# A change to a kernel

A Trainium2 kernel in Tile. Each change is traced through the code before it is run; then its result is given, and at the end why.

## The inputs

From the reference program:

~~~python
D_MODEL = 2048
BATCH = 1
SEQ = 512
DEPTH = 1
N_MIXERS = 4
PLE_DIM = 256
EPS = 1e-6
BLOCK = 128
SWA_HEADS = 32
SWA_KV_HEADS = 4
SWA_HEAD_DIM = 64
SWA_GROUP = SWA_HEADS // SWA_KV_HEADS
SWA_WIDTH = SWA_HEADS * SWA_HEAD_DIM
SWA_KV_WIDTH = SWA_KV_HEADS * SWA_HEAD_DIM
WINDOW = 128
REL_BUCKETS = 32
REL_MAX_DIST = 128
CONV_WIDTH = D_MODEL
CONV_TAPS = 3
SSM_WIDTH = D_MODEL
SSM_GROUP = 16
SSM_STATE = 64
SSM_GROUPS = SSM_WIDTH // SSM_GROUP
DT_MIN = 1e-3
DT_MAX = 1e-1
FOX_HEADS = 32
FOX_HEAD_DIM = 64
FOX_WIDTH = FOX_HEADS * FOX_HEAD_DIM
kernel_name = 'hybrid_swa_conv_s5_fox_trunk'
~~~

The reference program's inputs, by name, type and shape:

~~~text
x: float32 [1, 512, 2048]
p: float32 [1, 1, 512, 256]
norm_g: float32 [1, 2048]
final_g: float32 [2048]
rel_bias: float32 [32, 32]
swa_w_in: float32 [1, 2048, 4608]
swa_w_out: float32 [1, 2048, 2048]
swa_sinks: float32 [1, 32]
conv_w_in: float32 [0, 2048, 8192]
conv_kernel: float32 [0, 3, 2048]
conv_w_out: float32 [0, 2048, 2048]
ssm_w_in: float32 [0, 2048, 4096]
ssm_lam_re: float32 [0, 128, 64]
ssm_lam_im: float32 [0, 128, 64]
ssm_log_dt: float32 [0, 128]
ssm_b_re: float32 [0, 128, 64, 16]
ssm_b_im: float32 [0, 128, 64, 16]
ssm_c_re: float32 [0, 128, 16, 64]
ssm_c_im: float32 [0, 128, 16, 64]
ssm_d: float32 [0, 2048]
ssm_w_glu: float32 [0, 2048, 4096]
ssm_b_glu: float32 [0, 4096]
ssm_w_out: float32 [0, 2048, 2048]
fox_w_in: float32 [0, 2048, 8192]
fox_w_fg: float32 [0, 2048, 32]
fox_b_fg: float32 [0, 32]
fox_w_out: float32 [0, 2048, 2048]
ple_proj: float32 [1, 256, 2048]
ple_norm: float32 [1, 2048]
ple_gate: float32 [1, 2048, 2048]
~~~

## The kernel

This version passes the check below. Parts that the changes do not touch are left out, as marked.

~~~python
from contextlib import ExitStack
from functools import partial as partial_of
import numpy as np
import concourse.bass as bass
import concourse.tile as tile
from concourse import mybir
from concourse.masks import make_identity
from concourse._compat import with_exitstack
F32 = mybir.dt.float32
F32R = mybir.dt.float32r
AF = mybir.ActivationFunctionType
ALU = mybir.AluOpType
AX = mybir.AxisListType
PSUM = bass.MemoryType.PSUM
D = 2048
S = 512
P = 128
KC = D // P
NB = S // P
HEADS = 32
KVH = 4
HD = 64
PAIRS = HEADS // 2
TWOS = PAIRS // 2
HB = P // 2
UNITS = S // HB
QB = P // 4
KEYS = P + QB
BUCKETS = 32
MAX_DIST = 128
WINDOW = 128
PLE = 256
EPS = 1e-6
MASKED = -3.0e38
TOEP = 384
WARM = 37
PAD = 48
def bucket_of(dist):
    exact = BUCKETS // 2
    d = np.maximum(dist, 1).astype(np.float32)
    large = exact + (
        np.log(d / exact) / np.log(MAX_DIST / exact) * (BUCKETS - exact)
    ).astype(np.int32)
    large = np.minimum(large, BUCKETS - 1)
    return np.where(dist < exact, dist, large).astype(np.int32)
@with_exitstack
def trunk_kernel(ctx: ExitStack, tc: tile.TileContext, a: dict):
    nc = tc.nc
    def pool(name, bufs=1, **kw):
        return ctx.enter_context(tc.tile_pool(name=name, bufs=bufs, **kw))
    ctx.enter_context(tc.manual_schedule(engines={mybir.EngineType.PE, mybir.EngineType.SP}))
# ... lines 52 to 54 left out
    others = {"s": banks_s.enter_context(tc.tile_pool(name="psum_s", bufs=2, space=PSUM))}
    const.tile([P, PAD], F32, name="pad")
    pn = const.tile([P, KC], F32, name="pn")
    whole = pool("whole", bufs=4)
    wpool = pool("wpool", bufs=3)
    acts = pool("acts", bufs=KC // 2)
    mid = ExitStack()
    more = mid.enter_context(tc.tile_pool(name="more", bufs=KC // 2))
    def quarter(name):
        return whole.tile([P, 4, S], F32, tag="quarter", name=name)
    def bank(name, tag):
        return others.get(tag, psum).tile([P, 512], F32, tag=tag, name=name)
    WE = 1024
    class Weights:
        def __init__(self, ahead):
            self.srcs, self.ahead, self.raw, self.made = [], ahead, [], []
        def add(self, src):
            self.srcs.append(src)
        def load(self, upto):
            for i in range(len(self.raw), upto):
                self.raw.append(wpool.tile([P, WE], F32, tag="wraw", name=f"wraw{i}"))
                nc.sync.dma_start(self.raw[i], self.srcs[i])
        def _make(self, i):
            self.load(i + 1)
            raw = self.raw[i]
            hi = wpool.tile([P, WE], F32R, tag="whi", name=f"whi{i}")
            lo = wpool.tile([P, WE], F32R, tag="wlo", name=f"wlo{i}")
            nc.scalar.copy(hi, raw)
            nc.vector.tensor_sub(lo, raw, hi.bitcast(F32))
            self.made.append(tuple(t.rearrange("p (k c) -> p k c", k=8) for t in (hi, lo)))
        def get(self, i):
            while len(self.made) <= min(i + self.ahead, len(self.srcs) - 1):
                self._make(len(self.made))
            return self.made[i]
    W = Weights(ahead=2)
    def mm3(ps, sh, sl, mh, ml, first, last, more=False):
        nc.tensor.matmul(ps, sh, mh, start=first, stop=False, skip_group_check=more)
        nc.tensor.matmul(ps, sh, ml, start=False, stop=False, skip_group_check=more)
        nc.tensor.matmul(ps, sl, mh, start=False, stop=last, skip_group_check=more)
    sinkb = const.tile([P, TWOS], F32, name="sinkb")
    ident = const.tile([P, P], F32, name="ident")
    make_identity(nc, ident)
    warm = const.tile([P, 1], F32, name="warm")
    nc.vector.memset(warm, 1.0)
    nc.scalar.activation(warm, warm, AF.Sqrt)
    ones = nc.const_aps.tensor(1.0, [P, P], mybir.dt.bfloat16)
    warm_ps = bank("warm_ps", "p")
    for _ in range(WARM):
        nc.tensor.matmul(warm_ps[:, :P], ones, ones, start=True, stop=True)
    xh, xl = [], []
    q_ps = {t: bank(f"qps{t}", "p") for t in range(2)}
    kt_ps = [bank(f"ktps{t}", "s") for t in range(2)]
    v_ps = [bank(f"vps{t}", "ttoo"[t]) for t in range(NB)]
    rstd1 = const.tile([P, NB], F32, name="rstd1")
    ssq1 = const.tile([P, NB], F32, name="ssq1")
    def run(gen):
        for _ in gen:
            pass
    def rsqrt_mean(out, ssq, n, nm):
        w = out.shape[-1]
        ms = const.tile([P, w], F32, name=f"ms_{nm}")
        rt = const.tile([P, w], F32, name=f"rt_{nm}")
        y = const.tile([P, w], F32, name=f"y_{nm}")
        t = const.tile([P, w], F32, name=f"t_{nm}")
        nc.vector.tensor_scalar(ms, ssq, 1.0 / n, EPS, op0=ALU.mult, op1=ALU.add)
        nc.scalar.activation(rt, ms, AF.Sqrt)
        yield
        nc.vector.reciprocal(y, rt)
        nc.vector.tensor_mul(t, y, y)
        nc.vector.tensor_mul(t, t, ms)
        nc.vector.tensor_scalar(t, t, -0.5, 1.5, op0=ALU.mult, op1=ALU.add)
        nc.vector.tensor_mul(out, y, t)
    q_at = {int(0.5 + 3.516 * (c // 2)) - 2 + c % 2: c for c in range(2, PAIRS)}
    kinds, g = [], 0
    for m in range(2 * PAIRS - 2):
        if m in q_at:
            kinds.append(("q", q_at[m]))
        else:
            kinds.append(("g", g))
            g += 1
    for kind, c in kinds:
        for n in range(2):
            W.add(a["w_gate_in" if kind == "g" else "w_q"][c][:, n * WE : (n + 1) * WE])
    kvq = mid.enter_context(tc.tile_pool(name="kvq", bufs=1))
    rb = kvq.tile([P, S], F32, name="rb")
    pre = ExitStack()
    start_pool = pre.enter_context(tc.tile_pool(name="start", bufs=3))
    for k in range(KC):
        both = start_pool.tile([P, 2, 768], F32R, tag="w0s", name=f"w0s{k}")
        wh, wl = both[:, 0], both[:, 1]
        xg = start_pool.tile([P, S + 1], F32, tag="xr", name=f"xr{k}")
        nc.sync.dma_start(xg, a["xT"][k * P : (k + 1) * P, :])
        xr, g1 = xg[:, :S], xg[:, S:]
        w0 = start_pool.tile([P, 768], F32, tag="w0", name=f"w0_{k}")
# ... lines 149 to 152 left out
        h = room.tile([P, S], F32R, tag="ah", name=f"xh{k}")
        l = room.tile([P, S], F32R, tag="al", name=f"xl{k}")
# ... lines 155 to 192 left out
        if k == 9:
            run(rsqrt_mean(rstd1, ssq1, D, "r1"))
            rdram = tc.dram_tile([NB, P], F32, name="rdram")
            nc.gpsimd.dma_start(rdram.rearrange("t p -> p t"), rstd1)
            nc.gpsimd.dma_start(rb, rdram.rearrange("t p -> (t p)").partition_broadcast(P))
        if k == 10:
            for h in range(4):
                nc.sync.dma_start(sinkb[QB * h : QB * h + QB], a["sinks"][h].partition_broadcast(QB))
            nc.sync.dma_start(pn, a["ple_norm"])
    W.load(3)
    W.get(0)
    Q = {}
    def evac_q(c, ps):
        d, u = divmod(c, 2)
        if u == 0:
            Q[d] = kvq.tile([P, S // QB, 4, QB], F32R, tag="q", name=f"q{d}", bufs=2)
        nc.vector.scalar_tensor_tensor(out=ps, in0=ps, scalar=HD ** -0.5, in1=rb, op0=ALU.mult, op1=ALU.mult)
        halves = slice(0, 64), slice(64, 128)
        for e in range(2):
            src = ps[halves[e]].rearrange("p (s q) -> p s q", q=QB)
            hi, lo = Q[d][halves[e], :, 2 * u + e], Q[d][halves[1 - e], :, 2 * u + e]
            nc.scalar.copy(hi, src)
            nc.vector.tensor_sub(lo, src, hi.bitcast(F32))
    seam = ExitStack()
    seam.enter_context(
        tc.manual_schedule(engines={getattr(mybir.EngineType, v) for v in ("PE", "SP", "DVE", "Activation")})
    )
    for c in range(2):
        evac_q(c, q_ps[c])
    kt = [kvq.tile([P, S], F32, name=f"kt{t}") for t in range(2)]
    K = {}
    def make_key(h):
        t, e = divmod(h, 2)
        k = K[h] = kvq.tile([P, 2, S], F32R, tag="k", name=f"k{h}", bufs=2)
        same = slice(64 * e, 64 * e + 64)
        for o in (slice(0, 64), slice(64, 128)):
            nc.scalar.copy(k[o, 0], kt[t][same])
        for o in (slice(0, 64), slice(64, 128)):
            nc.vector.tensor_sub(k[o, 1], kt[t][same], k[same, 0].bitcast(F32))
    heads = lambda v: v.rearrange("p (h d) -> p h d", h=KVH)
    V = [kvq.tile([P, KVH, 2, HD], F32R, name=f"V{t}") for t in range(NB)]
    def split(dst, v):
        nc.scalar.copy(dst[:, :, 0, :], heads(v))
        nc.vector.tensor_sub(dst[:, :, 1, :], heads(v), dst[:, :, 0, :].bitcast(F32))
    nc.vector.tensor_mul(kt[0], kt_ps[0], rb)
    make_key(0)
    nc.vector.tensor_mul(kt[1], kt_ps[1], rb)
    full = quarter("values").rearrange("p k (t c) -> p (k t) c", t=2)
    values = [full[:, t] for t in range(NB)]
    for t in range(NB):
        nc.vector.tensor_scalar_mul(values[t], v_ps[t][:, :256], rstd1[:, t : t + 1])
        nc.vector.scalar_tensor_tensor(
            out=values[t], in0=v_ps[t][:, 256:], scalar=rstd1[:, t : t + 1], in1=values[t], op0=ALU.mult, op1=ALU.add
        )
    split(V[0], values[0])
    seam.close()
    misc = quarter("misc")
    relb, tvec = misc[:HEADS, 1, :BUCKETS], misc[:HEADS, 2, :TOEP]
    nc.gpsimd.dma_start(relb, a["rel"])
    nc.gpsimd.memset(tvec, MASKED)
    exact = BUCKETS // 2
    bk = bucket_of(np.arange(WINDOW))
    nc.gpsimd.tensor_copy(tvec[:, P - 1 : P - 1 + exact], relb[:, :exact])
    for b in range(exact, BUCKETS):
        d = np.nonzero(bk == b)[0]
        if len(d):
            lo, n = P - 1 + int(d.min()), len(d)
            nc.gpsimd.tensor_copy(tvec[:, lo : lo + n], relb[:, b : b + 1].to_broadcast([HEADS, n]))
    tdram = tc.dram_tile([HEADS, TOEP], F32, name="tdram")
    nc.gpsimd.dma_start(tdram, tvec)
    pre.close()
    banks_s.close()
    spsum = mid.enter_context(tc.tile_pool(name="psum_w", bufs=1, space=PSUM))
    apool = mid.enter_context(tc.tile_pool(name="attn", bufs=1, reuse_waits="tile"))
    U, T, PT, O, gates, biases = {}, {}, {}, {}, {}, {}
    DV = apool.tile([P, NB - 1, 2, KVH * 2 * HD], F32R, name="DV")
    apool.tile([P, 8], F32, name="pad2")
    diffs = {}
    def make_diff(n):
        if n == 1:
            diffs["all"] = quarter("diffs").rearrange("p k t -> p (k t)")
        w = KVH * HD
        v = values[0] if n == 3 else diffs["all"][:, 3 * S + (n - 1) * w : 3 * S + n * w]
        lower, upper = slice(0, HB), slice(HB, P)
        nc.gpsimd.tensor_sub(v[lower], values[n][lower], values[n - 1][lower])
        nc.gpsimd.tensor_sub(v[upper], values[n - 1][upper], values[n][upper])
        dst = diffs["all"][:, (n - 1) * S : n * S].bitcast(F32R)
        split(dst.rearrange("p (h l d) -> p h l d", h=KVH, l=2), v)
    def spread_diff(n):
        src = diffs["all"][:, (n - 1) * S : n * S]
        for b in range(2):
            for o in range(2):
                nc.sync.dma_start(DV[HB * o : HB * o + HB, n - 1, b].bitcast(F32), src[HB * b : HB * b + HB])
    def first_chores(i):
        if i == 0:
            for n in range(1, NB):
                make_diff(n)
        if 1 <= i < NB:
            split(V[i], values[i])
            spread_diff(i)
    def load_bias(d):
        biases[d] = apool.tile([P, KEYS], F32, tag="bias", name=f"bias{d}", bufs=2)
        for h in range(4):
            src = bass.AP(
                tensor=tdram.tensor, offset=tdram.offset + (4 * d + h) * TOEP + P - QB, ap=[[1, QB], [1, KEYS]]
            )
            nc.sync.dma_start(biases[d][QB * h : QB * h + QB], src)
    def scores(i):
        d, g = divmod(i, UNITS)
        if g == 4 and d + 1 < TWOS:
            load_bias(d + 1)
        key = K[d // 2]
        s_ps = spsum.tile([P, 2, S], F32, tag="w", name=f"s{i}")
        number = [min(2 * g + u + 1, 5) * QB for u in range(2)]
        for u in range(2):
            first, n = max(2 * g + u - 4, 0) * QB, number[u]
            st = Q[d][:, 2 * g + u].rearrange("p h q -> p (h q)")
            nc.tensor.matmul(s_ps[:, u, : 2 * n], st, key[:, :, first : first + n], start=True, stop=True)
        W = KEYS + 2
        t = apool.tile([P, 2, W], F32, tag="t", name=f"t{i}", bufs=3)
        at = t[:, 0, 0:1]
        def two(of, stride, n):
            return bass.AP(tensor=at.tensor, offset=at.offset + of, ap=[at.ap[0], [stride, 2], [1, n]])
        late = QB if g >= 2 else 0
        seen = [t[:, 0, 0 : P + 1], t[:, 1, 1 + late : P + 2 + late] if late else t[:, 1, 0 : P + 1]]
        both = two(0, W + 1 + late if late else W, P + 1)
        pr = [t[:, u, 1 + late * u : 1 + late * u + P] for u in range(2)]
        nc.gpsimd.tensor_copy(two(0, W + W - 1 if late else W, 1), sinkb[:, d : d + 1].unsqueeze(1).to_broadcast([P, 2, 1]))
        bias = biases[d][:, ::-1]
        if g < 2:
            for u, n in enumerate(number):
                if n < P:
                    nc.gpsimd.memset(t[:, u, 1 + n : 1 + P], MASKED)
                nc.vector.tensor_add(t[:, u, 1 : 1 + n], s_ps[:, u, :n], bias[:, KEYS - n :])
            for u, n in enumerate(number):
                nc.vector.tensor_add(t[:, u, 1 : 1 + n], s_ps[:, u, n : 2 * n], t[:, u, 1 : 1 + n])
        else:
            x = t[:, :, 1 : 1 + KEYS]
            nc.vector.tensor_add(x, s_ps[:, :, :KEYS], bias.unsqueeze(1).to_broadcast([P, 2, KEYS]))
            nc.vector.tensor_add(x, s_ps[:, :, KEYS : 2 * KEYS], x)
            nc.vector.tensor_max(two(1, W + P, QB), t[:, :, 1 : 1 + QB], t[:, :, 1 + P : 1 + KEYS])
        sm = apool.tile([P, 24], F32, tag="sm", name=f"sm{i}", bufs=4)
        nc.vector.tensor_reduce(sm[:, 0:2], both, axis=AX.X, op=ALU.max, negate=True)
        for u in range(2):
            su = seen[u]
            nc.scalar.activation(su, su, AF.Exp, bias=sm[:, u : u + 1], accum_out=sm[:, 2 + u : 3 + u])
        nc.vector.reciprocal(sm[:, 4:6], sm[:, 2:4])
        T[i] = apool.tile([P, 2, P], F32, tag="pr", name=f"pr{i}", bufs=3)
        for u in range(2):
            out, src = T[i][:, u], pr[u]
            if late and (g + u) % 2:
                out = out.rearrange("p (h k) -> p h k", h=2)[:, ::-1]
                src = src.rearrange("p (h k) -> p h k", h=2)
            nc.scalar.mul(out, src, sm[:, 4 + u : 5 + u])
    def turn(i):
        d, g = divmod(i, UNITS)
        pr = T.pop(i)
        pt = bank(f"pt{i}", "t")[:, :256]
        for u in range(2):
            nc.tensor.transpose(pt[:, u * P : (u + 1) * P], pr[:, u, :], ident)
        r = apool.tile([P, 2, 256], F32R, tag="r", name=f"r{i}", bufs=2)
        rh, rl = (r[:, l].rearrange("p (h u q) -> p u h q", h=4, u=2) for l in range(2))
        src = pt.rearrange("p (u h q) -> p u h q", u=2, h=4)
        nc.scalar.copy(rh, src)
        nc.vector.tensor_sub(rl, src, rh.bitcast(F32))
        own = None
        if g >= 2:
            own = apool.tile([P, 2, 256], F32R, tag="own", name=f"own{i}", bufs=2)
            rows = slice(0, P) if g % 2 else slice(0, HB)
            flat = lambda v: v[rows].rearrange("p l (u q) -> p (l u) q", q=HB)
            sign = -1 if g % 2 else 1
            nc.gpsimd.affine_select(
                out=flat(own), in_=flat(r).bitcast(F32), pattern=[[0, 8], [sign, HB]], compare_op=ALU.is_ge, fill=0.0,
                base=-HB - 1 if g % 2 else 0, channel_multiplier=-sign,
            )
            here, there = slice(HB, P), slice(0, HB)
            if g % 2 == 0:
                here, there = there, here
            nc.scalar.copy(own[there, 0], own[here, 1].bitcast(F32))
        PT[i] = (r, own)
    def weigh(i):
        d, g = divmod(i, UNITS)
        n, b = divmod(g, 2)
        kv = d // 2
        r, own = PT.pop(i)
        if g == 0:
            U[d] = apool.tile([P, 2, S], F32, tag="u", name=f"u{d}", bufs=3)
        if b == 0:
            O[d] = bank(f"o{i}", "o").rearrange("p (b u e q) -> p b u e q", b=2, u=2, e=2)
        ops = O[d]
        out = ops[:, b].rearrange("p u e q -> p (u e q)")
        first = V[0 if n == 0 else n - 1 + b][:, kv]
        for low in range(2):
            nc.tensor.matmul(out, first, r[:, low], start=low == 0, stop=own is None and low == 1)
        if own is not None:
            nc.tensor.matmul(
                out, DV[:, n - 1, b, kv * 2 * HD : (kv + 1) * 2 * HD], own[:, 0], start=False, stop=True
            )
        if b:
            tmp = apool.tile([P, 2, 2, HB], F32, tag="tmp", name=f"tmp{i}", bufs=1)
            dst = U[d][:, :, n * P : (n + 1) * P].rearrange("p u (b q) -> p b u q", b=2)
            for e, (o, x) in enumerate(((slice(0, 64), slice(64, 128)), (slice(64, 128), slice(0, 64)))):
                nc.scalar.copy(tmp[o], ops[x, :, :, e, :])
                nc.vector.tensor_add(dst[o], ops[o, :, :, e, :], tmp[o])
        if g == UNITS - 1:
            for c in (2 * d, 2 * d + 1):
                weighed.add(c)
                if c in open_gates:
                    due.append(c)
    weighed, open_gates, due = set(), set(), []
    ah, al = {}, {}
    def gate_value():
        c = due.pop(0)
        src = gates[c // 4][:, c % 4, :]
        nc.vector.scalar_tensor_tensor(
            out=src, in0=src, scalar=0.5, in1=U[c // 2][:, c % 2], op0=ALU.mult, op1=ALU.mult
        )
    def open_gate(c, ps):
        x = gates[c // 4][:, c % 4, :]
        nc.vector.tensor_mul(x, ps, rb)
        nc.scalar.activation(ps, x, AF.Tanh, scale=0.5)
        nc.vector.scalar_tensor_tensor(out=x, in0=ps, scalar=1.0, in1=x, op0=ALU.add, op1=ALU.mult)
        open_gates.add(c)
        if c in weighed:
            due.append(c)
    def blk(t):
        return slice(t * P, (t + 1) * P)
    rooms = []
    ORDER_OUT, ORDER_PLE = (1, 7, 2, 6, 5, 3, 4), (2, 7, 1, 6, 5, 3, 4)
    summed, copies, adds = {}, [], []
    def block(nm, r, c, jj, m):
        return a[nm][2 * (c - 1) + jj, 4 * (r - 1) + m]
    SUMS = [("w_out", 7), ("w_out", 5), ("w_out", 6), ("ple_gate", 7), ("ple_gate", 5)]
    for nm, p in SUMS:
# ... lines 427 to 432 left out
    SUM_STEPS = 2 * len(copies) + 6
    def sum_weights(i):
        if i % 2 == 0 and i // 2 < len(copies):
            nc.sync.dma_start(*copies[i // 2])
        elif i % 2 == 1 and 0 <= i // 2 - 3 < len(adds):
            nc.gpsimd.dma_start(*adds[i // 2 - 3], accum_op=ALU.add, max_dma_last_dim=8192)
    class Pieces:
        def __init__(self):
            self.specs, self.base, self.made, self.grown, self.due = [], {}, {}, {}, []
        def add(self, kind, srcs, key=None):
            self.specs.append((kind, srcs, key))
        def _prepare(self, i):
            kind, src, key = self.specs[i]
            if kind == "grow":
                t = self.grown[key]
                nc.gpsimd.dma_start(t, src, accum_op=ALU.add)
            else:
                if kind == "seed":
                    t = self.grown[key] = rooms[0].tile([P, WE], F32, tag="grown", name=f"grown{i}", bufs=8)
                else:
                    t = wpool.tile([P, WE], F32, tag="wraw", name=f"braw{i}")
                nc.sync.dma_start(t.rearrange("p (k c) -> p k c", k=2) if kind == "proj" else t, src)
            self.base[i] = t
        def _split(self, i):
            raw = self.base.pop(i)
            hi = wpool.tile([P, WE], F32R, tag="whi", name=f"bhi{i}")
            lo = wpool.tile([P, WE], F32R, tag="wlo", name=f"blo{i}")
            nc.scalar.copy(hi, raw)
            nc.vector.tensor_sub(lo, raw, hi.bitcast(F32))
            self.made[i] = tuple([t[:, :512], t[:, 512:]] for t in (hi, lo))
        def split_last(self, k, hi, lo):
            i = len(self.specs) - 8 + k
            raw = self.base.pop(i)
            nc.scalar.copy(hi, raw)
            nc.vector.tensor_sub(lo, raw, hi.bitcast(F32))
            self.made[i] = tuple([t[:, :512], t[:, 512:]] for t in (hi, lo))
        done = 0
        def ahead(self, i):
            last = len(self.specs) - 9
            for n in range(max(i, 0), min(i + 6, last) + 1):
                kind = self.specs[n][0]
                if n not in self.base and n >= self.done and kind != "grow" and (kind == "seed" or n <= i + 3):
                    self._prepare(n)
            while self.done <= min(i + 2, last):
                self._split(self.done)
                self.done += 1
        def get(self, i):
            self.ahead(i)
            key = self.specs[i][2]
            if key is not None:
                n = next((n for n in range(i + 1, len(self.specs)) if self.specs[n][2] == key), None)
                if n is not None:
                    self.due.append((i + 6, n))
            while self.due and self.due[0][0] <= i:
                self._prepare(self.due.pop(0)[1])
            return self.made.pop(i)
    B = Pieces()
    def add_stage(nm, order):
        at = {}
        def add_embeds(p, jj):
            if nm == "ple_gate" and p in (1, 5, 3, 4):
                j = jj + 2 * (p in (5, 3))
                B.add("proj", a["ple_proj"].rearrange("(k p) d -> p k d", p=P)[:, :, j * 512 : (j + 1) * 512])
# ... lines 496 to 515 left out
    class Forms:
        def __init__(self, quarters, nm):
            self.q, self.nm, self.made = quarters, nm, {}
        def steps(self, p):
            self.made[p] = []
            for h in range(2):
                a11, a21 = self.q[h][:, :, :256], self.q[h][:, :, 256:]
                a12, a22 = self.q[2 + h][:, :, :256], self.q[2 + h][:, :, 256:]
                if self.nm == "o":
                    src, sub = {
                        1: (a11, None), 7: (a11, (a21, a11)), 2: (a12, None), 6: (a11, (a22, a11)),
                        5: (a21, (a21, a22)), 3: (a12, (a12, a11)), 4: (a22, None),
                    }[p]
                else:
                    src, sub = {
                        2: (a12, None), 7: (a21, (a21, a11)), 1: (a11, None), 6: (a21, (a22, a21)),
                        5: (a11, (a11, a21)), 3: (a12, (a12, a21)), 4: (a22, None),
                    }[p]
                if sub:
                    nc.vector.tensor_sub(src, *sub)
                    yield
                for n in range(2):
                    v = src[:, 2 * n : 2 * n + 2]
                    fh = acts.tile([P, 2, 256], F32R, tag="ah", name=f"fh{self.nm}{p}_{h}{n}")
                    fl = acts.tile([P, 2, 256], F32R, tag="al", name=f"fl{self.nm}{p}_{h}{n}")
                    if p == 1:
                        nc.scalar.mul(fh, v, -1.0)
                        nc.vector.scalar_tensor_tensor(
                            out=fl, in0=v, scalar=-1.0, in1=fh.bitcast(F32), op0=ALU.mult, op1=ALU.subtract
                        )
                    else:
                        nc.scalar.copy(fh, v)
                        nc.vector.tensor_sub(fl, v, fh.bitcast(F32))
                    self.made[p].append((fh, fl))
                    yield
    out_forms = Forms(gates, "o")
    first_form = out_forms.steps(1)
    def projections():
        for m, (kind, c) in enumerate(kinds):
            ps = bank(f"{kind}ps{c}", "p")
            for k in range(KC):
                if m == len(kinds) - 1 and k % 8 == 0:
                    B.ahead(k // 8 - 2)
                if m == len(kinds) - 1 and 2 <= k:
                    next(first_form, None)
                wh, wl = W.get(2 * m + k // 8)
                mm3(ps, wh[:, k % 8, :], wl[:, k % 8, :], xh[k], xl[k], k == 0, k == KC - 1)
                if k == KC - 1:
                    if kind == "q":
                        evac_q(c, ps)
                    else:
                        g = c // 4
                        if c % 4 == 0:
                            gates[g] = quarter(f"gate{g}")
                        open_gate(c, ps)
                yield
    proj = projections()
    during = ExitStack()
    during.enter_context(
        tc.manual_schedule(engines={getattr(mybir.EngineType, v) for v in ("PE", "SP", "Pool")})
    )
    load_bias(0)
    for _ in range(KC):
        next(proj)
    blocks = TWOS * UNITS
    left = KC * (len(kinds) - 1)
    for i in range(blocks + 3):
        if 2 <= i < blocks + 2:
            turn(i - 2)
        if 3 <= i:
            weigh(i - 3)
        if i < blocks:
            scores(i)
            first_chores(i)
            if i in (6, 20, 36):
                make_key(1 + i // 16)
        todo = left // (blocks + 2 - i) if i < blocks + 2 else 0
        left -= todo
        for n in range(todo):
            if n == 5 and due:
                gate_value()
            next(proj)
        if i < blocks:
            for n in range(i * SUM_STEPS // blocks, (i + 1) * SUM_STEPS // blocks):
                sum_weights(n)
    for _ in proj:
        pass
    while due:
        gate_value()
    during.close()
    mid.close()
    others["s"] = pool("psum_s2", space=PSUM, bufs=2, reuse_waits="tile")
    late = pool("late", reuse_waits="tile")
    rooms.append(late)
    x1 = [late.tile([P, NB, 512], F32, name=f"x1_{j}") for j in range(4)]
    fg = late.tile([P, D], F32, name="fg")
    pTh = late.tile([P, 2, S], F32R, name="pTh")
    pTl = late.tile([P, 2, S], F32R, name="pTl")
    ssq2 = const.tile([P, NB, 4], F32, name="ssq2")
    ssq3 = const.tile([P, NB, 5], F32, name="ssq3")
    chain = {}
    def banks(p, jj, nm):
        if p in (6, 5, 3):
            return chain[jj]
        tag = ("to" if p in (7, 2) else "sp")[jj]
        ps = [bank(f"{nm}{p}_{jj}_{tb}", tag) for tb in range(2)]
        if p == 1:
            chain[jj] = ps
        return ps
    later = []
    def some_later(parts):
        for _ in range(-(-len(later) // parts)):
            later.pop(0)()
    def unit(p, jj, at, forms, todo):
        ps = banks(p, jj, forms.nm)
        f = forms.made[p]
# ... lines 632 to 642 left out
    def load_x(j):
        nc.sync.dma_start(x1[j], a["x"].rearrange("(t p) d -> p t d", p=P)[:, :, j * 512 : (j + 1) * 512])
    def partial(nm):
        return late.tile([P, 2, 2, 512], F32, tag="partial", name=nm, bufs=2)
    def squares(t, j):
        junk = late.tile([P, 512], F32, tag="junk", name=f"junk{j}_{t}", bufs=3)
        nc.scalar.activation(junk, x1[j][:, t, :], AF.Square, accum_out=ssq2[:, t, j : j + 1])
    hT = {}
    def turn(kp, th, tag):
        g = kp // 2
        if g not in hT:
            hT[g] = quarter(f"hT{g}")
        tp = bank(f"tp{kp}_{th}", tag)
        for n in range(2):
            k = 2 * kp + n
            for tb in range(2):
                src = x1[k // 4][:, 2 * th + tb, (k % 4) * P : (k % 4 + 1) * P]
                nc.tensor.transpose(tp[:, (2 * n + tb) * P : (2 * n + tb + 1) * P], src, ident)
        for n in range(2):
            k = 2 * kp + n
            nc.scalar.mul(hT[g][:, k % 4, th * 256 : th * 256 + 256], tp[:, n * 256 : n * 256 + 256], pn[:, k : k + 1])
# ... lines 664 to 683 left out
    for n, p in enumerate(ORDER_OUT):
        nxt = out_forms.steps(ORDER_OUT[n + 1]) if n < 6 else iter(())
        for jj in range(2):
            later.extend(held.pop(waiting.get((p, jj)), ()))
            calls = iter(range(4))
            def todo():
                part = x_at.get((p, jj, next(calls)))
                if part is not None:
                    load_x(part)
                next(nxt, None)
                if p == 4:
                    for tag in "to":
                        if turns:
                            turn(*turns.pop(0), tag)
                    if jj:
                        next(ple_first, None)
# ... lines 700 to 712 left out
    rstd2 = const.tile([P, NB], F32, name="rstd2")
    ss2 = const.tile([P, NB], F32, name="ss2")
    pT = wpool.tile([P, WE], F32, tag="wraw", name="pT").rearrange("p (k t) -> p k t", k=2)
# ... lines 716 to 718 left out
    done = {t: 0 for t in range(NB)}
    def embed(t, w, tag, c=slice(0, 512)):
        e_ps = bank(f"e{t}_{done[t]}", tag)
        for k in range(2):
            mm3(e_ps[:, c], pTh[:, k, blk(t)], pTl[:, k, blk(t)], w[0][k][:, c], w[1][k][:, c], k == 0, k == 1)
        return e_ps
    def gated(t, j, zin, z, e_ps, c=slice(0, 512)):
        n = done[t]
        done[t] += 1
        xt = x1[j][:, t, c]
        nc.scalar.activation(z, zin, AF.Sigmoid, scale=rstd2[:, t : t + 1])
        yield
        nc.vector.tensor_mul(z, e_ps[:, c], z)
        nc.vector.tensor_add(xt, xt, z)
        yield
        if (t, j) != (3, 1):
            nc.scalar.activation(z, xt, AF.Square, accum_out=ssq3[:, t, n : n + 1])
        else:
            nc.vector.scalar_tensor_tensor(
                out=z, in0=xt, scalar=1.0, in1=xt, op0=ALU.mult, op1=ALU.mult, accum_out=ssq3[:, t, n : n + 1]
            )
    def gain(j):
        return fg[:, j * 512 : (j + 1) * 512]
    def by_gain(t, j):
        nc.vector.tensor_mul(x1[j][:, t, :], x1[j][:, t, :], gain(j))
    def store(t, j, queue=nc.sync):
        queue.dma_start(a["out"][t * P : (t + 1) * P, j * 512 : (j + 1) * 512], x1[j][:, t, :])
    def row(t, j, yn):
        xt = x1[j][:, t, :]
        nc.vector.scalar_tensor_tensor(out=xt, in0=xt, scalar=yn, in1=gain(j), op0=ALU.mult, op1=ALU.mult)
    s2, s7 = partial("s2"), partial("s7")
    turns = [(kp, 1) for kp in range(4)]
    def gate(p, jj, ps, e):
        zs = []
        for tb in range(2):
            v2, v7 = s2[:, jj, tb], s7[:, jj, tb]
            if p == 2:
                nc.scalar.copy(v2, ps[tb])
            elif p == 7:
                nc.scalar.copy(v7, ps[tb])
            elif p == 1:
# ... lines 760 to 766 left out
            else:
                zs.append((tb, 2 + jj, ps[tb], late.tile([P, 512], F32, tag="junk", name=f"z{jj}_{tb}", bufs=3)))
        return [gated(*z, e[z[0]]) for z in zs]
    def gate_later(*v):
        zs = gate(*v)
        later[:0] = [partial_of(next, z, None) for _ in range(3) for z in zs]
    spare = late.tile([P, 2 * WE], F32R, name="spare")
    rooms4 = {}
    early = {(5, 0, 3): 0, (5, 1, 2): 1, (5, 1, 3): 2, (3, 0, 1): 3, (3, 0, 3): 4, (3, 1, 0): 5, (3, 1, 2): 6}
    def split_last(k):
        if k == 0:
            B.split_last(k, spare[:, :WE], spare[:, WE:])
            return
        if k % 2:
            rooms4[(k - 1) // 2] = quarter(f"last{k}").rearrange("p k t -> p (k t)").bitcast(F32R)
        lo = late.tile([P, WE], F32R, tag="grown", name=f"low{k}", bufs=8)
        B.split_last(k, rooms4[(k - 1) // 2][:, (k - 1) % 2 * WE : ((k - 1) % 2 + 1) * WE], lo)
    for n, p in enumerate(ORDER_PLE[:-1]):
# ... lines 785 to 791 left out
        for jj in range(2):
            calls = iter(range(4))
            def todo():
                k = early.get((p, jj, next(calls)))
                if turns:
# ... lines 797 to 818 left out
    f = ple_forms.made[4]
    def block(jj, tb, tag, e_tag, c=slice(0, 512)):
        ps = bank(f"last{jj}_{tb}_{c.start}", tag)
        for k in range(8):
            fh, fl = f[k // 2]
            bh, bl = B.made[at_ple[4, jj] + k // 2]
            mm3(ps[:, c], fh[:, k % 2, blk(tb)], fl[:, k % 2, blk(tb)], bh[k % 2][:, c], bl[k % 2][:, c], k == 0, k == 7)
        e_ps = embed(2 + tb, w[jj], e_tag, c)
        z = s2[:, jj, tb, c]
        def opened():
            nc.vector.tensor_sub(z, ps[:, c], z)
            return gated(2 + tb, jj, z, z, e_ps, c)
        return opened
# ... lines 832 to 839 left out
    yn2 = const.tile([P, 3], F32, name="yn2")
    ssum = const.tile([P, 3], F32, name="ssum")
# ... lines 842 to 877 left out
    base, ms, rt, im, ys, nw, yn = (const.tile([P, 1], F32, name=f"{v}_3") for v in ("base", "ms", "rt", "im", "ys", "nw", "yn"))
# ... lines 879 to 892 left out
    lastsq = ssq3[:, 3, n - 1 : n]
    nc.scalar.activation(rt, lastsq, AF.Sqrt, scale=1.0 / D, bias=base)
    nc.vector.scalar_tensor_tensor(out=ms, in0=lastsq, scalar=1.0 / D, in1=base, op0=ALU.mult, op1=ALU.add)
    nc.vector.reciprocal(im, ms)
    nc.scalar.mul(ys, rt, im)
    nc.vector.scalar_tensor_tensor(out=nw, in0=rt, scalar=im, in1=rt, op0=ALU.mult, op1=ALU.mult)
    nc.vector.tensor_scalar(nw, nw, -0.5, 1.5, op0=ALU.mult, op1=ALU.add)
    nc.scalar.mul(yn, ys, nw)
    def scaled(x):
        nc.vector.tensor_scalar(x, x, ys, nw, op0=ALU.mult, op1=ALU.mult)
    xs = [x1[j][:, 3, :] for j in range(4)]
    scaled(xs[0])
    store(3, 0)
    nc.scalar.mul(xs[2], xs[2], yn)
    store(3, 2)
    scaled(xs[1][:, :256])
    nc.vector.scalar_tensor_tensor(
        out=xs[1][:, 256:], in0=xs[1][:, 256:], scalar=yn, in1=gain(1)[:, 256:], op0=ALU.mult, op1=ALU.mult
    )
    store(3, 1)
    nc.scalar.mul(xs[3][:, :256], xs[3][:, :256], yn)
    scaled(xs[3][:, 256:])
    store(3, 3, nc.scalar)
def laid_out(i):
    f = lambda v: np.ascontiguousarray(v)
    w = np.asarray(i["swa_w_in"])[0]
    tiles = lambda v: f(v.reshape(KC, P, -1, P).transpose(2, 1, 0, 3).reshape(-1, P, KC * P))
    quads = lambda v: f(
        np.asarray(v).reshape(8, 2, P, 4, 512).transpose(3, 0, 2, 1, 4).reshape(4, 8, P, 1024)
    )
    qw = HEADS * HD
    kvw = KVH * HD
    x = np.asarray(i["x"])[0]
    cols = lambda v: f(np.asarray(v).reshape(KC, P).T)
    return {
        "x": f(x),
        "xT": f(np.concatenate([x.T, np.asarray(i["norm_g"][0])[:, None]], axis=1)),
        "w_first": f(
            np.concatenate([w[:, qw : qw + 2 * kvw], w[:, : 2 * P]], axis=1).reshape(KC, P, 768)
        ),
        "w_q": tiles(w[:, :qw]),
        "w_gate_in": tiles(w[:, qw + 2 * kvw :]),
        "w_out": quads(np.asarray(i["swa_w_out"])[0]),
        "ple_gate": quads(np.asarray(i["ple_gate"])[0]),
        "ple_norm": cols(i["ple_norm"][0]),
        "final_g": f(i["final_g"]),
        "rel": f(np.asarray(i["rel_bias"]).T),
        "sinks": f(np.asarray(i["swa_sinks"])[0].reshape(TWOS, 4).T),
        "pT": f(np.asarray(i["p"])[0, 0].T.reshape(2, P, S).transpose(1, 0, 2)),
        "ple_proj": f(np.asarray(i["ple_proj"])[0]),
    }
def kernel(**inputs):
# ... lines 945 to 948 left out
    for name, v in laid_out(inputs).items():
        arrays[f"in_{name}"] = v
        aps[name] = nc.dram_tensor(f"in_{name}", v.shape, mybir.dt.from_np(v.dtype), kind="ExternalInput").ap()
    aps["out"] = nc.dram_tensor("out_0", (S, D), F32, kind="ExternalOutput").ap()
    with tile.TileContext(nc) as tc, tc.manual_schedule(engines={mybir.EngineType.PE}):
# ... lines 954 to 957 left out
~~~

## The check

Each version is built for the chip and then run in the instruction-level simulator with its race detector on. The run must end, and the outputs must be finite and agree with the reference within bounds. A version can fail by a data race, a semaphore race, a deadlock, NaN or inf, wrong values, a read of memory that it has not written, or a refusal by the build. The simulator fills memory that was never written with NaN and refuses most reads of bytes that still belong to an earlier tile. Tile gives a tile its slot at its first write; tiles of one tag take their slots in the order in which the code first writes them, while other ready work may be reordered; a deadlock over slots is found when the kernel is built. The race detector takes semaphore waits and drains, with what follows from them, as order. Queue order serves between TensorE's matmuls and transposes, except in the row-tile case below; on another engine it does not order a compute instruction's write after an earlier compute instruction's read, whatever the distance. It also counts as data races, when nothing orders them, two engines on one PSUM bank and 32-partition quadrant, reads included; two matmuls from different row tiles of one tiling mode into one bank and quadrant; and two Pool instructions in which different Q7 cores both read or both write the same 16 partitions, the cores being counted from each operand's start partition. A wait on an engine's compute instruction covers its earlier compute instructions. Most reads of SBUF or PSUM bytes last written under another tensor's name are refused, padding included.

## Change 1, to the kernel above

~~~diff
--- before.py
+++ after.py
@@ -68,6 +68,7 @@
     class Weights:
         def __init__(self, ahead):
             self.srcs, self.ahead, self.raw, self.made = [], ahead, [], []
+            self.todo, self.asked, self.apart = [], 0, False
         def add(self, src):
             self.srcs.append(src)
         def load(self, upto):
@@ -83,8 +84,11 @@
             nc.vector.tensor_sub(lo, raw, hi.bitcast(F32))
             self.made.append(tuple(t.rearrange("p (k c) -> p k c", k=8) for t in (hi, lo)))
         def get(self, i):
-            while len(self.made) <= min(i + self.ahead, len(self.srcs) - 1):
-                self._make(len(self.made))
+            while self.asked <= min(i + self.ahead, len(self.srcs) - 1):
+                self.todo.append(partial_of(self._make, self.asked))
+                self.asked += 1
+            while self.todo and not (self.apart and i < len(self.made)):
+                self.todo.pop(0)()
             return self.made[i]
     W = Weights(ahead=2)
     def mm3(ps, sh, sl, mh, ml, first, last, more=False):
@@ -206,36 +210,50 @@
         d, u = divmod(c, 2)
         if u == 0:
             Q[d] = kvq.tile([P, S // QB, 4, QB], F32R, tag="q", name=f"q{d}", bufs=2)
-        nc.vector.scalar_tensor_tensor(out=ps, in0=ps, scalar=HD ** -0.5, in1=rb, op0=ALU.mult, op1=ALU.mult)
         halves = slice(0, 64), slice(64, 128)
-        for e in range(2):
-            src = ps[halves[e]].rearrange("p (s q) -> p s q", q=QB)
-            hi, lo = Q[d][halves[e], :, 2 * u + e], Q[d][halves[1 - e], :, 2 * u + e]
-            nc.scalar.copy(hi, src)
-            nc.vector.tensor_sub(lo, src, hi.bitcast(F32))
-    seam = ExitStack()
-    seam.enter_context(
-        tc.manual_schedule(engines={getattr(mybir.EngineType, v) for v in ("PE", "SP", "DVE", "Activation")})
+        def scaled():
+            nc.vector.scalar_tensor_tensor(out=ps, in0=ps, scalar=HD ** -0.5, in1=rb, op0=ALU.mult, op1=ALU.mult)
+        def split(low):
+            for e in range(2):
+                src = ps[halves[e]].rearrange("p (s q) -> p s q", q=QB)
+                hi, lo = Q[d][halves[e], :, 2 * u + e], Q[d][halves[1 - e], :, 2 * u + e]
+                if low:
+                    nc.vector.tensor_sub(lo, src, hi.bitcast(F32))
+                else:
+                    nc.scalar.copy(hi, src)
+        return scaled, partial_of(split, False), partial_of(split, True)
+    during = ExitStack()
+    during.enter_context(
+        tc.manual_schedule(
+            engines={getattr(mybir.EngineType, v) for v in ("PE", "SP", "DVE", "Activation", "Pool")}
+        )
     )
     for c in range(2):
-        evac_q(c, q_ps[c])
+        for part in evac_q(c, q_ps[c]):
+            part()
     kt = [kvq.tile([P, S], F32, name=f"kt{t}") for t in range(2)]
     K = {}
     def make_key(h):
         t, e = divmod(h, 2)
         k = K[h] = kvq.tile([P, 2, S], F32R, tag="k", name=f"k{h}", bufs=2)
         same = slice(64 * e, 64 * e + 64)
-        for o in (slice(0, 64), slice(64, 128)):
-            nc.scalar.copy(k[o, 0], kt[t][same])
-        for o in (slice(0, 64), slice(64, 128)):
-            nc.vector.tensor_sub(k[o, 1], kt[t][same], k[same, 0].bitcast(F32))
+        def part(low):
+            for o in (slice(0, 64), slice(64, 128)):
+                if low:
+                    nc.vector.tensor_sub(k[o, 1], kt[t][same], k[same, 0].bitcast(F32))
+                else:
+                    nc.scalar.copy(k[o, 0], kt[t][same])
+        return partial_of(part, False), partial_of(part, True)
     heads = lambda v: v.rearrange("p (h d) -> p h d", h=KVH)
     V = [kvq.tile([P, KVH, 2, HD], F32R, name=f"V{t}") for t in range(NB)]
     def split(dst, v):
-        nc.scalar.copy(dst[:, :, 0, :], heads(v))
-        nc.vector.tensor_sub(dst[:, :, 1, :], heads(v), dst[:, :, 0, :].bitcast(F32))
+        return (
+            lambda: nc.scalar.copy(dst[:, :, 0, :], heads(v)),
+            lambda: nc.vector.tensor_sub(dst[:, :, 1, :], heads(v), dst[:, :, 0, :].bitcast(F32)),
+        )
     nc.vector.tensor_mul(kt[0], kt_ps[0], rb)
-    make_key(0)
+    for part in make_key(0):
+        part()
     nc.vector.tensor_mul(kt[1], kt_ps[1], rb)
     full = quarter("values").rearrange("p k (t c) -> p (k t) c", t=2)
     values = [full[:, t] for t in range(NB)]
@@ -244,8 +262,8 @@
         nc.vector.scalar_tensor_tensor(
             out=values[t], in0=v_ps[t][:, 256:], scalar=rstd1[:, t : t + 1], in1=values[t], op0=ALU.mult, op1=ALU.add
         )
-    split(V[0], values[0])
-    seam.close()
+    for part in split(V[0], values[0]):
+        part()
     misc = quarter("misc")
     relb, tvec = misc[:HEADS, 1, :BUCKETS], misc[:HEADS, 2, :TOEP]
     nc.gpsimd.dma_start(relb, a["rel"])
@@ -277,19 +295,21 @@
         nc.gpsimd.tensor_sub(v[lower], values[n][lower], values[n - 1][lower])
         nc.gpsimd.tensor_sub(v[upper], values[n - 1][upper], values[n][upper])
         dst = diffs["all"][:, (n - 1) * S : n * S].bitcast(F32R)
-        split(dst.rearrange("p (h l d) -> p h l d", h=KVH, l=2), v)
+        diffs[n] = split(dst.rearrange("p (h l d) -> p h l d", h=KVH, l=2), v)
     def spread_diff(n):
         src = diffs["all"][:, (n - 1) * S : n * S]
         for b in range(2):
             for o in range(2):
                 nc.sync.dma_start(DV[HB * o : HB * o + HB, n - 1, b].bitcast(F32), src[HB * b : HB * b + HB])
-    def first_chores(i):
-        if i == 0:
-            for n in range(1, NB):
-                make_diff(n)
-        if 1 <= i < NB:
-            split(V[i], values[i])
-            spread_diff(i)
+    def first_chores(i, step):
+        if step == 0 and i < NB - 1:
+            make_diff(i + 1)
+        if step and 1 <= i < NB:
+            diffs[i][step - 1]()
+            if step == 2:
+                spread_diff(i)
+        if step and 1 <= i - 2 < NB:
+            split(V[i - 2], values[i - 2])[step - 1]()
     def load_bias(d):
         biases[d] = apool.tile([P, KEYS], F32, tag="bias", name=f"bias{d}", bufs=2)
         for h in range(4):
@@ -318,11 +338,13 @@
         both = two(0, W + 1 + late if late else W, P + 1)
         pr = [t[:, u, 1 + late * u : 1 + late * u + P] for u in range(2)]
         nc.gpsimd.tensor_copy(two(0, W + W - 1 if late else W, 1), sinkb[:, d : d + 1].unsqueeze(1).to_broadcast([P, 2, 1]))
+        for u, n in enumerate(number):
+            if n < P:
+                nc.gpsimd.memset(t[:, u, 1 + n : 1 + P], MASKED)
+        yield
         bias = biases[d][:, ::-1]
         if g < 2:
             for u, n in enumerate(number):
-                if n < P:
-                    nc.gpsimd.memset(t[:, u, 1 + n : 1 + P], MASKED)
                 nc.vector.tensor_add(t[:, u, 1 : 1 + n], s_ps[:, u, :n], bias[:, KEYS - n :])
             for u, n in enumerate(number):
                 nc.vector.tensor_add(t[:, u, 1 : 1 + n], s_ps[:, u, n : 2 * n], t[:, u, 1 : 1 + n])
@@ -333,10 +355,13 @@
             nc.vector.tensor_max(two(1, W + P, QB), t[:, :, 1 : 1 + QB], t[:, :, 1 + P : 1 + KEYS])
         sm = apool.tile([P, 24], F32, tag="sm", name=f"sm{i}", bufs=4)
         nc.vector.tensor_reduce(sm[:, 0:2], both, axis=AX.X, op=ALU.max, negate=True)
+        yield
         for u in range(2):
             su = seen[u]
             nc.scalar.activation(su, su, AF.Exp, bias=sm[:, u : u + 1], accum_out=sm[:, 2 + u : 3 + u])
+        yield
         nc.vector.reciprocal(sm[:, 4:6], sm[:, 2:4])
+        yield
         T[i] = apool.tile([P, 2, P], F32, tag="pr", name=f"pr{i}", bufs=3)
         for u in range(2):
             out, src = T[i][:, u], pr[u]
@@ -355,6 +380,7 @@
         src = pt.rearrange("p (u h q) -> p u h q", u=2, h=4)
         nc.scalar.copy(rh, src)
         nc.vector.tensor_sub(rl, src, rh.bitcast(F32))
+        yield
         own = None
         if g >= 2:
             own = apool.tile([P, 2, 256], F32R, tag="own", name=f"own{i}", bufs=2)
@@ -365,11 +391,13 @@
                 out=flat(own), in_=flat(r).bitcast(F32), pattern=[[0, 8], [sign, HB]], compare_op=ALU.is_ge, fill=0.0,
                 base=-HB - 1 if g % 2 else 0, channel_multiplier=-sign,
             )
+        PT[i] = (r, own)
+        yield
+        if own is not None:
             here, there = slice(HB, P), slice(0, HB)
             if g % 2 == 0:
                 here, there = there, here
             nc.scalar.copy(own[there, 0], own[here, 1].bitcast(F32))
-        PT[i] = (r, own)
     def weigh(i):
         d, g = divmod(i, UNITS)
         n, b = divmod(g, 2)
@@ -388,6 +416,7 @@
             nc.tensor.matmul(
                 out, DV[:, n - 1, b, kv * 2 * HD : (kv + 1) * 2 * HD], own[:, 0], start=False, stop=True
             )
+        yield
         if b:
             tmp = apool.tile([P, 2, 2, HB], F32, tag="tmp", name=f"tmp{i}", bufs=1)
             dst = U[d][:, :, n * P : (n + 1) * P].rearrange("p u (b q) -> p b u q", b=2)
@@ -398,23 +427,26 @@
             for c in (2 * d, 2 * d + 1):
                 weighed.add(c)
                 if c in open_gates:
-                    due.append(c)
-    weighed, open_gates, due = set(), set(), []
-    ah, al = {}, {}
-    def gate_value():
-        c = due.pop(0)
+                    chores.append(partial_of(gate_value, c))
+    weighed, open_gates = set(), set()
+    chores = []
+    def gate_value(c):
         src = gates[c // 4][:, c % 4, :]
         nc.vector.scalar_tensor_tensor(
             out=src, in0=src, scalar=0.5, in1=U[c // 2][:, c % 2], op0=ALU.mult, op1=ALU.mult
         )
     def open_gate(c, ps):
         x = gates[c // 4][:, c % 4, :]
-        nc.vector.tensor_mul(x, ps, rb)
-        nc.scalar.activation(ps, x, AF.Tanh, scale=0.5)
-        nc.vector.scalar_tensor_tensor(out=x, in0=ps, scalar=1.0, in1=x, op0=ALU.add, op1=ALU.mult)
-        open_gates.add(c)
-        if c in weighed:
-            due.append(c)
+        def opened():
+            nc.vector.scalar_tensor_tensor(out=x, in0=ps, scalar=1.0, in1=x, op0=ALU.add, op1=ALU.mult)
+            open_gates.add(c)
+            if c in weighed:
+                chores.append(partial_of(gate_value, c))
+        return (
+            lambda: nc.vector.tensor_mul(x, ps, rb),
+            lambda: nc.scalar.activation(ps, x, AF.Tanh, scale=0.5),
+            opened,
+        )
     def blk(t):
         return slice(t * P, (t + 1) * P)
     rooms = []
@@ -551,7 +583,10 @@
     out_forms = Forms(gates, "o")
     first_form = out_forms.steps(1)
     def projections():
+        parts = {}
         for m, (kind, c) in enumerate(kinds):
+            while any(v in chores for v in parts.get(m - 2, ())):
+                chores.pop(0)()
             ps = bank(f"{kind}ps{c}", "p")
             for k in range(KC):
                 if m == len(kinds) - 1 and k % 8 == 0:
@@ -561,53 +596,70 @@
                 wh, wl = W.get(2 * m + k // 8)
                 mm3(ps, wh[:, k % 8, :], wl[:, k % 8, :], xh[k], xl[k], k == 0, k == KC - 1)
                 if k == KC - 1:
-                    if kind == "q":
-                        evac_q(c, ps)
-                    else:
-                        g = c // 4
-                        if c % 4 == 0:
-                            gates[g] = quarter(f"gate{g}")
-                        open_gate(c, ps)
+                    if kind == "g" and c % 4 == 0:
+                        gates[c // 4] = quarter(f"gate{c // 4}")
+                    parts[m] = (evac_q if kind == "q" else open_gate)(c, ps)
+                    chores.extend(parts[m])
                 yield
     proj = projections()
-    during = ExitStack()
-    during.enter_context(
-        tc.manual_schedule(engines={getattr(mybir.EngineType, v) for v in ("PE", "SP", "Pool")})
-    )
     load_bias(0)
-    for _ in range(KC):
+    W.apart = True
+    for n in range(KC):
         next(proj)
+        if n % 4 == 3 and W.todo:
+            W.todo.pop(0)()
     blocks = TWOS * UNITS
     left = KC * (len(kinds) - 1)
+    def some(of, n=1):
+        for _ in range(min(n, len(of))):
+            of.pop(0)()
+    softmax = iter(())
     for i in range(blocks + 3):
-        if 2 <= i < blocks + 2:
-            turn(i - 2)
-        if 3 <= i:
-            weigh(i - 3)
-        if i < blocks:
-            scores(i)
-            first_chores(i)
-            if i in (6, 20, 36):
-                make_key(1 + i // 16)
+        before, softmax = softmax, scores(i) if i < blocks else iter(())
+        turned = turn(i - 2) if 2 <= i < blocks + 2 else iter(())
+        value = weigh(i - 3) if 3 <= i else iter(())
+        next(turned, None)
+        next(value, None)
+        next(softmax, None)
+        next(turned, None)
+        next(before, None)
+        next(softmax, None)
+        first_chores(i, 0)
+        if i in (6, 20, 36):
+            chores.extend(make_key(1 + i // 16))
         todo = left // (blocks + 2 - i) if i < blocks + 2 else 0
         left -= todo
-        for n in range(todo):
-            if n == 5 and due:
-                gate_value()
-            next(proj)
+        for n in range(max(todo, 6)):
+            if n < todo:
+                next(proj)
+            if n == 0:
+                first_chores(i, 1)
+                some(W.todo)
+                some(chores, 2 if len(chores) > 3 else 1)
+            elif n == 2:
+                next(value, None)
+            elif n == 3:
+                next(turned, None)
+                next(softmax, None)
+            elif n == 4:
+                first_chores(i, 2)
+                some(chores)
+            elif n == 5:
+                next(softmax, None)
         if i < blocks:
             for n in range(i * SUM_STEPS // blocks, (i + 1) * SUM_STEPS // blocks):
                 sum_weights(n)
     for _ in proj:
         pass
-    while due:
-        gate_value()
+    while chores:
+        some(chores)
     during.close()
     mid.close()
     others["s"] = pool("psum_s2", space=PSUM, bufs=2, reuse_waits="tile")
     late = pool("late", reuse_waits="tile")
     rooms.append(late)
-    x1 = [late.tile([P, NB, 512], F32, name=f"x1_{j}") for j in range(4)]
+    x1s = late.tile([P, 4, NB, 512], F32, name="x1s")
+    x1 = [x1s[:, j] for j in range(4)]
     fg = late.tile([P, D], F32, name="fg")
     pTh = late.tile([P, 2, S], F32R, name="pTh")
     pTl = late.tile([P, 2, S], F32R, name="pTl")
@@ -741,8 +793,8 @@
         return fg[:, j * 512 : (j + 1) * 512]
     def by_gain(t, j):
         nc.vector.tensor_mul(x1[j][:, t, :], x1[j][:, t, :], gain(j))
-    def store(t, j, queue=nc.sync):
-        queue.dma_start(a["out"][t * P : (t + 1) * P, j * 512 : (j + 1) * 512], x1[j][:, t, :])
+    def store(t, j):
+        nc.sync.dma_start(a["out"][t * P : (t + 1) * P, j * 512 : (j + 1) * 512], x1[j][:, t, :])
     def row(t, j, yn):
         xt = x1[j][:, t, :]
         nc.vector.scalar_tensor_tensor(out=xt, in0=xt, scalar=yn, in1=gain(j), op0=ALU.mult, op1=ALU.mult)
@@ -901,18 +953,19 @@
     def scaled(x):
         nc.vector.tensor_scalar(x, x, ys, nw, op0=ALU.mult, op1=ALU.mult)
     xs = [x1[j][:, 3, :] for j in range(4)]
+    def scaled_by_gain(x, c):
+        nc.vector.scalar_tensor_tensor(out=x, in0=x, scalar=yn, in1=gain(1)[:, c], op0=ALU.mult, op1=ALU.mult)
     scaled(xs[0])
     store(3, 0)
     nc.scalar.mul(xs[2], xs[2], yn)
-    store(3, 2)
     scaled(xs[1][:, :256])
-    nc.vector.scalar_tensor_tensor(
-        out=xs[1][:, 256:], in0=xs[1][:, 256:], scalar=yn, in1=gain(1)[:, 256:], op0=ALU.mult, op1=ALU.mult
+    scaled_by_gain(xs[1][:, 256:], slice(256, 512))
+    nc.sync.dma_start(
+        a["out"][3 * P :, 512 : 3 * 512].rearrange("p (j c) -> p j c", j=2), x1s[:, 1:3, 3, :]
     )
-    store(3, 1)
     nc.scalar.mul(xs[3][:, :256], xs[3][:, :256], yn)
     scaled(xs[3][:, 256:])
-    store(3, 3, nc.scalar)
+    store(3, 3)
 def laid_out(i):
     f = lambda v: np.ascontiguousarray(v)
     w = np.asarray(i["swa_w_in"])[0]
~~~

### Trace

**Step 1. The hunks in order.**
- `Weights`: `get` now queues `_make` calls in `todo`. Tags wraw, whi and wlo.
- `evac_q`, `make_key` and `split` now return closures instead of emitting. Tags q and k, tiles V.
- `during` opens earlier and fixes the order on all five engines.
- `make_diff`, `first_chores`: diffs and V splits spread over blocks 0 to 5.
- `scores`, `turn`, `weigh`: generators. Tags w, t, sm, pr, r, own, o, tmp, u.
- `open_gate`, `gate_value`: closures in `chores`, on the p banks and gate quarters.
- `projections`: appends parts to `chores`, with a guard on `parts[m - 2]`.
- Main loop: pops chores at n == 0 and n == 4.
- `x1` becomes views of `x1s`; two output stores merge into one.

**Step 2. The `Weights` queue.** Is `made[i]` present at `return`? With `apart`, `while self.todo and not (self.apart and i < len(self.made))` pops until index i exists. The first queued make is 3, asked at k = 8 of projection 0. It is popped at n = 11, after the matmuls on pair 0 (k 0 to 7) are in the stream, so whi's first reused slot has no later reader. Later one make is asked per 8 steps and one is popped per block of 7 steps. This closes.

**Step 3. Slots under fixed order.** Could a new tile be written ahead of an old tile's last reader in program order?
- t, bufs 3: t(i) is written in block i, and t(i-3) is last read in block i-2 through `next(before, None)`.
- pr, bufs 3: pr(i) is written in block i+1 and transposed in block i+2.
- r, bufs 2: r(j-2) is written in block j, and r(j-4) was read by `weigh` in block j-1.
- own: its second stage comes after `next(value, None)`. It closes likewise.
- w, one buffer: s(i-1) is consumed in block i-1's second stage.
- k: K[2] is written from block 20, and K[0] is last read in block 15.
- q: Q[2] is written from block 11, and Q[0] is last read in block 7.
- quarter: values, misc, diffs and gate0 fill four slots. gate1 comes at projection 8, after values is read for the last time in block 5.

No cycle appears in these.

**Step 4. The p banks.** The guard `while any(v in chores for v in parts.get(m - 2, ()))` emits all readers of projection m-2 before bank m is taken. It protects the bank. It does not by itself say that Q is complete before a score reads it.

**Step 5. Where the q projections fall.** `q_at` has key `int(0.5 + 3.516 * (c // 2)) - 2 + c % 2`. For c = 2, int(4.016) - 2 = 2; for c = 3 it is 3. So kinds starts g0, g1, q2, q3, g2, q4, q5. Head pairs 2 and 3 fill Q[1], which `scores(8)` is the first to read (d = 1, g = 0).

**Step 6. Counting steps.** There are 30 kinds. Sixteen steps run before the loop, so left = 464 and todo = 464 // 66 = 7. The next values (457 // 65, 450 // 64, down to 415 // 59 at i = 7) are also 7. Projection m ends on loop step 16m, where its three parts are appended. Block i covers steps 7i+1 to 7i+7.

**Step 7. The chore queue by hand.** A block pops one at n = 0 (two only if `len(chores) > 3`) and one at n = 4, each after that n's `next(proj)`.
- Start: 3, from g0.
- i = 0: 2, then 1.
- i = 1: 0.
- i = 2: step 16 is n = 1, +3; n = 4 leaves 2.
- i = 3: 1, then 0.
- i = 4: step 32 is n = 3, +3 (q2); n = 4 leaves 2.
- i = 5: 1, then 0.
- i = 6: `make_key(1)` adds 2; n = 0 leaves 1, n = 4 leaves 0. Step 48 is n = 5, +3 (q3: scaled, high, low).
- i = 7, steps 50 to 56: n = 0 sees length 3, which is not above 3, and pops `scaled`. n = 4 pops the high split. One chore is left: `partial_of(split, True)` for c = 3.

**Step 8. Does anything else drain it before the read?** The guard looks at `parts[3]` only when projection 5 starts, on step 65, in block 9. Projection 4 started on step 49 and looked at `parts[2]`. Gate values are first queued in block 10. `first_chores` touches V and diffs only. Nothing pops the low split before block 8.

**Step 9. The read.** Block 8 runs `next(turned, None)`, `next(value, None)`, `next(softmax, None)` before its n loop. The last emits the matmul with `st = Q[d][:, 2 * g + u].rearrange("p h q -> p (h q)")`: all 128 partitions, all four heads of Q[1]. For c = 3 the high halves are Q[1][0:64, :, 2] and Q[1][64:128, :, 3]. The low halves, Q[1][64:128, :, 2] and Q[1][0:64, :, 3], come from the chore still queued, which is popped in block 8 at n = 0. The matmul is earlier in the traced program, so no dependency makes it wait for that write. Q[1] takes the second of the two q slots for the first time, so no earlier q tile has written those bytes. The stationary operand therefore contains unwritten memory.

**Step 10. Is block 8 an isolated miss?** For Q[2], projection 6 ends on step 96, block 13 at n = 4. At least three pops follow before block 16, and the guard adds more. The first handover is enough for a failure.

**Step 11. The remaining places.** The memsets now precede the vector adds; they write columns 1+n to P, which the adds do not write, and g >= 2 has number 160, so none fires. V[1] is split in block 3 and first read in block 6. The merged store reads `x1s[:, 1:3, 3, :]` into columns 512 to 1535, which are j = 1 and 2, after all three writers. `add_stage`, `unit`, `gate` and `todo` are partly left out; the finding does not rest on them.

**Step 12. Weighing.** No slot cycle was found that would stop the build. The certain fault is the matmul of block 8 reading the low halves of Q[1] before their write. The matmul is traced before that write, so it occurs on every schedule. The bytes were never written, which forecasts an unwritten read.

Verdict before the run: it reads memory that it has not written, or goes out of bounds (chance of passing: 4 in 100).

### Result

The version read memory that it had not written, or went out of bounds.

~~~text
RuntimeError: Attempt to read data for sbuf tensor q1_1142 (id: 160) accessed memory that's partially uninitialized
~~~

## Trying a fix

Steps 7 to 9 found it: tensor q1_1142 is the tile q1, Q[1], whose low split for c = 3 is still queued. The same narrow margin recurs for Q[3], Q[5] and Q[7]. Draining `chores` in `scores` at g = 0 covers every handover, keys included.

~~~diff
--- before.py
+++ after.py
@@ -322,4 +322,6 @@
         if g == 4 and d + 1 < TWOS:
             load_bias(d + 1)
+        while g == 0 and chores:
+            chores.pop(0)()
         key = K[d // 2]
         s_ps = spsum.tile([P, 2, S], F32, tag="w", name=f"s{i}")
~~~

Projections 3, 6, 10, 13, 17, 20 and 24 end in blocks 6, 13, 22, 29, 38, 45 and 54, so each Q[d] has its parts queued before block 8d and the drain writes them before the matmul. Slots of q and k are already past their last readers. The new risk is small, since work only moves earlier. What remains is a fault hidden behind the first, in the left-out lines or in Pool's fixed order. Chance of passing: 82 in 100.

The patched version passed the check.

The passing run confirms the cure for Q[1] in the simulator; the patched version was not run on a chip. No run tested the later handovers alone. The drain gives more order than needed: at every g = 0 it also empties any gate work then queued, so some of the change's spreading over steps is lost. By the code, a drain over only the parts of Q[d] and its key, placed before that matmul, would suffice; it was not run.

## Why change 1 failed

The deciding rule: a matmul may not read memory never written, and a read traced ahead of a first write gets no dependency on it. In the earlier passing kernel `evac_q` emitted everything inline at the end of its projection, on step 48 for q3, so Q[1] was complete in block 6. A chip would be harmed (not run): by the code, the matmul multiplies low halves not yet computed.

The trace in hindsight. The forecast was right; steps 7 to 9 decided it and hold.

Step 3 says "Q[2] is written from block 11". Of the parts of projection 5 only the scaling part is popped in block 11, at n = 4, and it writes `ps`. The high copy, Q[2]'s first write, comes in block 12 at n = 0, so the slot still closes.

Step 10 says "the guard adds more". Before the scores matmul of block 16 it adds nothing: projection 7 starts on step 97 and finds `parts[5]` already emitted, and projection 8 starts on step 113, inside block 16 after that matmul. The ordinary pops suffice there. The step stops at Q[2], though q projections also end at n = 5 of blocks 22, 38 and 54, two blocks before their readers.

The first result settles that no build refusal came first. The pass of the patched version shows that the drain leaves no fault that the check can see. It does not show that Q[1] was the only one: carried on, the count of step 7 leaves the low split of projection 10 still queued when block 24 reads Q[3], and the drain cures that too.

To carry over. When inline writes become queued chores, run the queue by hand to the first reader of each tile, with the pops per block and the arrival position inside the block. A guard that protects the PSUM bank does not show that the SBUF tile is complete.
